# A change to a kernel

A Trainium2 kernel in raw Bass. Each change is traced through the code before it is run; then its result is given, and at the end why.

## The inputs

From the reference program:

~~~python
D_MODEL = 2048
BATCH = 1
SEQ = 256
DEPTH = 1
CHUNK = 64
Q_BLOCK = 128
ATTN_WIDTH = D_MODEL // 2
SSM_WIDTH = D_MODEL - ATTN_WIDTH
N_HEADS = 8
HEAD_DIM = ATTN_WIDTH // (2 * N_HEADS)
V_DIM = 2 * HEAD_DIM
ROT_DIM = HEAD_DIM // 4
ROPE_THETA = 500000.0
SSM_GROUP = 16
N_SSM_GROUPS = SSM_WIDTH // SSM_GROUP
SSM_STATE = 64
D_FF = 256 * ((8 * D_MODEL // 3 + 255) // 256)
IN_COLS = 3 * ATTN_WIDTH + SSM_WIDTH
N_MOD = 9
EPS = 1e-6
NEG_INF = -1e30
kernel_name = "hymba_diffattn_s5_macaron_block"
~~~

The reference program's inputs, by name, type and shape:

~~~text
x: float32 [1, 256, 2048]
c: float32 [1, 2048]
positions: int32 [1, 256]
w_ada: float32 [1, 2048, 18432]
b_ada: float32 [1, 18432]
ffn1_norm: float32 [1, 2048]
ffn1_w1: float32 [1, 2048, 5632]
ffn1_w3: float32 [1, 2048, 5632]
ffn1_w2: float32 [1, 5632, 2048]
mix_norm: float32 [1, 2048]
w_in: float32 [1, 2048, 4096]
q_norm: float32 [1, 64]
k_norm: float32 [1, 64]
lambda_q1: float32 [1, 64]
lambda_k1: float32 [1, 64]
lambda_q2: float32 [1, 64]
lambda_k2: float32 [1, 64]
attn_subln: float32 [1, 128]
ssm_a_re: float32 [1, 64, 64]
ssm_a_im: float32 [1, 64, 64]
ssm_log_dt: float32 [1, 64]
ssm_b_re: float32 [1, 64, 64, 16]
ssm_b_im: float32 [1, 64, 64, 16]
ssm_c_re: float32 [1, 64, 16, 64]
ssm_c_im: float32 [1, 64, 16, 64]
ssm_d: float32 [1, 64, 16]
w_glu: float32 [1, 1024, 1024]
b_glu: float32 [1, 1024]
ssm_out_norm: float32 [1, 1024]
w_out: float32 [1, 2048, 2048]
ffn2_norm: float32 [1, 2048]
ffn2_w1: float32 [1, 2048, 5632]
ffn2_w3: float32 [1, 2048, 5632]
ffn2_w2: float32 [1, 5632, 2048]
~~~

## The kernel

This version passes the check below. Parts that the changes do not touch are left out, as marked.

~~~python
from contextlib import ExitStack
import numpy as np
import concourse.bass as bass
from concourse import mybir
F32 = mybir.dt.float32
F32R = mybir.dt.float32r
I32 = mybir.dt.int32
ACT = mybir.ActivationFunctionType
ALU = mybir.AluOpType
AX = mybir.AxisListType
P = 128
D = 2048
T = 256
TT = T // P
KD = D // P
NB = 512
F = 5632
THIRDS = (4, 4, 3)
AW = 1024
SW = 1024
HEADS = 8
HD = 64
ROT = 16
GROUPS = 64
GC = 16
ST = 64
NT = GROUPS * ST // P
EPS = 1e-6
LAM_INIT = 0.8 - 0.6
ADA_FIRST = 8
ADA_PE_FMA = 4 * ADA_FIRST
NEG = -1e30
MAGIC = 1.5 * 2.0 ** 23
MAGIC16 = 1.5 * 2.0 ** 7
TWO_PI = 2.0 * np.pi
# ... lines 36 to 38 left out
INV_FREQ = [float(v) for v in (np.float32(500000.0) ** (-np.arange(0, 16, 2, dtype=np.float32) / np.float32(16)))]
SIN_SCALE = float(np.nextafter(np.float32(TWO_PI), np.float32(0)))
FFN_QUADS = sum(8 * n + 4 * n for n in THIRDS)
Q_FFN1 = 0
Q_WIN = FFN_QUADS
Q_GLU = Q_WIN + 32
Q_OUT = Q_GLU + 4
Q_FFN2 = Q_OUT + 16
FFN_PAIRS = sum(n + 2 for n in THIRDS)
J_FFN1 = 0
J_WIN = FFN_PAIRS
J_GLU = J_WIN + 4
J_OUT = J_GLU + 1
# ... lines 52 to 55 left out
T_U = T_H2 + 8
T_YG = T_U + 4
T_QK = T_YG + 4
T_A = T_QK + 8
A_FIRST = 4
T_Y2 = T_A + A_FIRST
T_A2 = T_Y2 + 4
T_AO = T_A2 + 2 * HEADS - A_FIRST
T_H3 = T_AO + 4
T_FFN2 = T_H3 + 8
FIRST_STEP = 10
XA_OUT = 24
XA_FFN2 = XA_OUT + 16
SSM_RD = 2
SSM_NF = 11
SMALL_IN = 16 * 17
def hi_count(bank):
    plain = ((T_U, 4), (T_QK, 8), (T_A, A_FIRST), (T_A2, 2 * HEADS - A_FIRST))
    return bank - sum(n for start, n in plain if start < bank)
def a_bank(i):
    return T_A + i if i < A_FIRST else T_A2 + i - A_FIRST
def build(nc, x, c, positions, w_ada, b_ada, ffn1_norm, ffn1_w1, ffn1_w3, ffn1_w2,
# ... lines 78 to 82 left out
    with ctx:
        def sb(name, shape, dt=F32):
            return ctx.enter_context(nc.sbuf_tensor(name, [P] + shape, dt))
        def overlay(first, *specs):
            with ExitStack() as s:
                if first:
                    s.enter_context(nc.sbuf_tensor(f"skip_{specs[0][0]}", [P, first // 4], F32))
                return [s.enter_context(nc.sbuf_tensor(n, [P] + shape, dt)) for n, shape, dt in specs]
        def sem(name):
            return ctx.enter_context(nc.semaphore(name))
        X = sb("X", [TT, D])
# ... lines 94 to 120 left out
        gain_col = sb("gain_col", [2])
        cs_pos = sb("cs_pos", [2, TT, 8])
        early_mask = diag[:].rearrange("p (t k) -> p t k", t=TT)
        (qt,) = overlay(0, ("qt", [8, T], F32))
        (qk_ss,) = overlay(8 * 1024, ("qk_ss", [64], F32))
        (kt,) = overlay(16 * 1024, ("kt", [8, T], F32))
        h_hi = sb("h_hi", [KD, T], F32R)
        h_lo = sb("h_lo", [KD, T], F32R)
        K = 1024
# ... lines 130 to 137 left out
        v_tok, ao, u_tok, q_tok, k_tok, ut = overlay(
            0, ("v_tok", [TT, AW], F32), ("ao", [TT, AW], F32), ("u_tok", [TT, SW], F32),
            ("q_tok", [TT, AW], F32), ("k_tok", [TT, AW], F32), ("ut", [8, T], F32))
# ... lines 141 to 166 left out
        def ps(name, n):
            return ctx.enter_context(nc.psum_tensor(name, [P, n, NB], F32))
        acc_a = ps("acc_a", 2)
        acc_b = ps("acc_b", 2)
        tr = ps("tr", 2)
# ... lines 172 to 184 left out
        tr_written = sem("tr_written")
        tr_hi = sem("tr_hi")
        tr_free = sem("tr_free")
        gate_diag = sem("gate_diag")
        gate_bcast = sem("gate_bcast")
        gate_saved = sem("gate_saved")
# ... lines 191 to 227 left out
        qk_ready = sem("qk_ready")
# ... lines 229 to 246 left out
        C_ARE, C_AIM, C_LDT = 0, 32, 64
        C_COND, C_N1, C_N2, C_N3, C_OUTN, C_SUBLN = 96, 112, 128, 144, 160, 168
        C_BADA = 176
        def wv(w):
            return w[0].rearrange("(k p) n -> p k n", p=P)
# ... lines 252 to 254 left out
        WIN_JOBS = [6, 7, 0, 1, 2, 3, 4, 5]
        x_v = x[0].rearrange("(t p) d -> p t d", p=P)
        out_v = out[0].rearrange("(t p) d -> p t d", p=P)
        def cols512(v, k, n):
            return v[:, 4 * k:4 * k + 4, bass.ds(n * NB, NB)]
        def thirds(q0, j0, t0):
            blk = 0
            for n in THIRDS:
                yield blk, n, q0, q0 + 8 * n, j0, t0
                blk, q0, j0, t0 = blk + n, q0 + 12 * n, j0 + n + 2, t0 + 2 * n
        def looped(eng, n, body):
            body(0)
            if n > 1:
                with eng.Fori(1, n) as i:
                    body(i)
# ... lines 270 to 272 left out
        def ada_up(layer, t, s, i):
            if layer == 1 and t == 0:
                return ADA_UP1[0] + s // 4, 2 * i, s % 4, s // 4, False
            if s < 4 and (layer == 1 or t == 0):
                return (ADA_UP1[t], i, s, 1, True) if layer == 1 else (ADA_UP2, i, s, 0, not isinstance(i, int))
            return None
        def ada_slots(layer, t, s, i):
            slots = ([] if s < 4 else [2 * s - 8, 2 * s - 7]) if t == 0 and isinstance(i, int) else [s]
            return [a for a in (ada_up(layer, t, x, i) for x in slots) if a]
        def ada_down(layer, t, s):
            if layer == 1 and s < 12:
                return ADA_DOWN1[t] + s // 4, 0, s % 4, s // 4 % 2, False
            return None
        def ada_done_up(layer, t, s, i):
            late = 6 if t == 0 and isinstance(i, int) else 4
            if layer == 1 and t == 0:
                if s == late:
                    return [(ADA_UP1[0], 2 * i, 0)]
                if s == 0 and not isinstance(i, int):
                    return [(ADA_UP1[0] - 1, 2 * i, 1)]
            elif s == late and layer == 1:
                return [(ADA_UP1[t], i, 1)]
            elif s == late and t == 0:
                return [(ADA_UP2, i, 0)]
            return []
        def ada_done_down(layer, t, s):
            if layer == 1 and t == 0 and s == 0:
                return [(ADA_UP1[0] + 2 * THIRDS[0] - 1, 0, 1)]
            if layer == 1 and s in (4, 8, min(12, 4 * THIRDS[t] - 1)):
                m = (s + 1) // 4 - 1
                return [(ADA_DOWN1[t] + m, 0, m % 2)]
            return []
        QUADS_IN_H = [{2: 0, 4: 1, 6: 2}, {6: 2}, {6: 2}]
        def attention_steps(s):
            i = A_FIRST + 2 * (s - 1)
            return [i, i + 1] if A_FIRST <= i < 2 * HEADS else []
        def stat(i):
            return small[:, 96 + 8 * (i % 2):104 + 8 * (i % 2)]
        def tile_steps(s):
            if s < FIRST_STEP:
                return []
            return range((s - FIRST_STEP) * NT // (32 - FIRST_STEP), (s + 1 - FIRST_STEP) * NT // (32 - FIRST_STEP))
        block = ctx.enter_context(nc.Block())
        @block.sync
        def _(sp):
            def load_quad(q, di, src):
                if q >= 4 or not isinstance(di, int):
                    sp.wait_ge(split, q - 3 + di)
                elif q == 0:
                    sp.wait_ge(ada_pe, ADA_FIRST)
                else:
                    sp.wait_ge(ada_fma, 12 * ADA_FIRST - 12 + 4 * q)
                sp.dma_start(raw[:, q % 4], src).then_inc(raw_landed[q % 4], 16)
            def load_ada(b, db, k):
                if 4 * b + k >= 4 * ADA_FIRST + 2 or not isinstance(db, int):
                    sp.wait_ge(ada_fma, 4 * (4 * b + k) - 4 - ADA_PE_FMA + 16 * db)
                sp.dma_start(ada[:, k % 2], cols512(ada_v, k, b + db)).then_inc(ada_landed[k % 2], 16)
            def load_first_ada(b):
                for k in range(4):
                    if not isinstance(b, int):
                        if k == 0:
                            sp.wait_ge(ada_pe, b + 0)
                        else:
                            sp.wait_ge(ada_fma, 12 * b + 4 * k - 12)
                    sp.dma_start(raw[:, k], cols512(ada_v, k, b)).then_inc(raw_landed[k], 16)
            def col(src, r0, n, tile, width=P):
                sp.dma_start(rows[r0:r0 + n, tile, 0:width], src).then_inc(small_in, 16)
# ... lines 340 to 363 left out
                        def quads(ss):
                            for s in ss:
                                load_quad(qu + s, 8 * i, cols512((w1, w3)[s // 4], s % 4, blk + i))
# ... lines 367 to 388 left out
            for s in range(32):
                load_quad(Q_WIN + s, 0, cols512(win_v, s % 4, WIN_JOBS[s // 4]))
                if s == 4:
                    sp.wait_ge(tr_free, T_H2 + 8)
                    sp.dma_start(dskip[:], ssm_d.rearrange("a g c -> a (g c)").to_broadcast([P, SW]))\
                        .then_inc(mix_in, 16)
# ... lines 395 to 418 left out
        def _(act):
            def round_quad(q, di):
                act.wait_ge(raw_landed[q % 4], 16 * (ADA_FIRST + q // 4 + 1) + 4 * di)
                if q >= 2 or not isinstance(di, int):
                    act.wait_ge(quads_used, q - 1 + di)
                nc.scalar.activation(w_hi[:, q % 2], raw[:, q % 4], ACT.Copy).then_inc(rounded, 1)
            def save_mod(b, db):
                act.wait_ge(cols_reduced, b + db + 1)
                bank = b % 2 if isinstance(db, int) and b < ADA_FIRST else 0
                nc.scalar.activation(mod[:, bass.ds(4 * b + 4 * db, 4)], misc[:, bank, 0:4], ACT.Copy)\
                    .then_inc(mod_saved, 1)
            def h_norm(base, x_ready_n):
                if x_ready_n:
                    act.wait_ge(x_added, x_ready_n)
                else:
                    act.wait_ge(x_in, 16)
                for t in range(TT):
                    nc.scalar.activation(xs[:, t], X[:, t], ACT.Square, accum_out=ssq[:, t:t + 1]).then_inc(ssum, 1)
            def hi_scaled(bank, m, hi, k0, scale, bias):
                act.wait_ge(tr_written, bank + 1)
                for kk in range(2):
                    k = 2 * m + kk
                    last = nc.scalar.activation(hi[:, k0 + k], tr[:, bank % 2, kk * T:(kk + 1) * T], ACT.Identity,
                                                bias=bias(k), scale=scale(k))
                last.then_inc(tr_hi, 1)
            def hi_plain(bank, dst):
                act.wait_ge(tr_written, bank + 1)
                nc.scalar.activation(dst, tr[:, bank % 2], ACT.Copy).then_inc(tr_hi, 1)
            def h_make(sub, bank0, q0):
                act.wait_ge(coef, sub + 1)
                for m in range(8):
                    if m in QUADS_IN_H[sub]:
                        round_quad(q0 + QUADS_IN_H[sub][m], 0)
                    hi_scaled(bank0 + m, m, h_hi, 0, lambda k: h_scale[:, k:k + 1], lambda k: h_shift[:, k:k + 1])
                round_quad(q0 + 3, 0)
            def hi_gt(bank, dk, b):
                act.wait_ge(tr_written, bank[0] + b + 1 + bank[1])
                nc.scalar.activation(gt_hi[:, bass.ds(4 * dk + 2 * b, 2)].rearrange("p k t -> p (k t)"),
                                     tr[:, b], ACT.Copy).then_inc(tr_hi, 1)
            def save_gate(gg, n):
                act.wait_ge(gate_bcast, gg + 1)
                nc.scalar.activation(gate[:, n * NB:(n + 1) * NB], misc[:, 1], ACT.Copy).then_inc(gate_saved, 1)
            def ffn(layer, q0, j0, t0):
                for t, (blk, n, qu, qd, jp, tb) in enumerate(thirds(q0, j0, t0)):
                    def silu(i):
                        act.wait_ge(quads_used, qu + 4 + 8 * i)
                        if jp or not isinstance(i, int):
                            act.wait_ge(job_read[1], jp + i)
                        nc.scalar.activation(s1[:], acc_a[:], ACT.Silu).then_inc(job_read[0], 1)
                    def up(i):
                        peeled = isinstance(i, int)
                        for s in range(8):
                            if not (t == 0 and peeled and s < 4):
                                round_quad(qu + s, 8 * i)
                            if s == 2 and not peeled:
                                for b in range(2):
                                    hi_gt((tb, 2 * i - 2), i - 1, b)
                            if s == 5:
                                silu(i)
                            for b, db, _ in ada_done_up(layer, t, s - 1, i):
                                save_mod(b, db)
# ... lines 480 to 491 left out
            def save_proj(j):
                act.wait_ge(quads_used, Q_WIN + 4 * j + 4)
                dst = (u_tok, q_tok, k_tok, v_tok)[j // 2][:, :, (j % 2) * NB:(j % 2 + 1) * NB]
                nc.scalar.activation(dst, pairs[j % 2][:], ACT.Copy).then_inc(job_read[j % 2], 1)
            def copy_bank(bank, dst):
                act.wait_ge(tr_written, bank + 1)
                nc.scalar.activation(dst, tr[:, bank % 2], ACT.Copy).then_inc(tr_free, 1)
            for i, (c0, n) in enumerate(((0, 96), (96, 73), (C_BADA, 128), (C_BADA + 128, 16))):
                act.wait_ge(cols_t, i + 1)
                nc.scalar.activation(cols[:, c0:c0 + n], tr[:, i % 2, 0:n], ACT.Copy).then_inc(cols_saved, 1)
                if i == 1:
                    act.wait_ge(cols_saved, 2)
# ... lines 504 to 510 left out
            nc.scalar.activation(sc[:, 5], sc[:, 4], ACT.Abs).then_inc(act_c, 1)
            nc.scalar.activation(sc[:, 6], sc[:, 4], ACT.Sin, scale=-SIN_SCALE).then_inc(act_c, 1)
            act.wait_ge(act_c, 3)
            nc.scalar.activation(sc[:, 7], sc[:, 5], ACT.Sin, scale=-SIN_SCALE, bias=half_pi[:, 0:1])\
# ... lines 515 to 517 left out
            for i in range(8):
                act.wait_ge(cols_t, 4 + i + 1)
                dst = (bt_re, bt_im)[i // 4][:, 2 * (i % 4):2 * (i % 4) + 2].rearrange("p a b -> p (a b)")
                nc.scalar.activation(dst, tr[:, i % 2, 0:256], ACT.Copy).then_inc(cols_saved, 1)
            h_norm(0, 0)
            for b in range(3, ADA_FIRST):
# ... lines 524 to 531 left out
            def step(ins):
                steps[0] += 1
                ins.then_inc(act_c, 1)
            def phase_parts(r):
                kp, xx, yy = parts[r % 2]
                if r >= 2:
                    act.wait_ge(nf_ready, r - 1)
                step(nc.scalar.activation(kp[:], iota_t[:], ACT.Identity, scale=psi[:, r:r + 1], bias=magic[:, 0:1]))
                nc.scalar.activation(xx[:], iota_t[:], ACT.Copy, scale=psi_hi[:, r:r + 1])
                nc.scalar.activation(yy[:], iota_t[:], ACT.Copy, scale=psi_lo[:, r:r + 1])
                act.wait_ge(act_c, steps[0])
                nc.scalar.activation(kp[:], kp[:], ACT.Identity, bias=magic[:, 1:2]).then_inc(parts_ready, 1)
            def angles():
                act.wait_ge(ang_ready, 1)
                nc.scalar.activation(cs_pos[:, 1], ang[:, 0], ACT.Sin, scale=-SIN_SCALE)
                step(nc.scalar.activation(ang[:, 1], ang[:, 0], ACT.Abs))
                act.wait_ge(act_c, steps[0])
                nc.scalar.activation(cs_pos[:, 0], ang[:, 1], ACT.Sin, scale=-SIN_SCALE, bias=half_pi[:, 0:1])\
                    .then_inc(trig_ready, 1)
                act.wait_ge(lam_in, 1)
                nc.scalar.activation(small[:, 2:4], small[:, 0:2], ACT.Exp).then_inc(lam_ex, 1)
            def cos_sin(r):
# ... lines 554 to 562 left out
                act.wait_ge(act_c, steps[0])
                nc.scalar.activation(cs[r % 4][:, 0], ab[:], ACT.Sin, scale=-SIN_SCALE, bias=half_pi[:, 0:1])\
                    .then_inc(cs_ready, 1)
            def gelu(hf):
                act.wait_ge(ysum_ready, hf + 1)
                yv = u_tok[:, :, hf * NB:(hf + 1) * NB]
                nc.scalar.activation(yv, yv, ACT.Gelu_apprx_tanh).then_inc(yg_ready, 1)
            for s in range(33):
                if s >= 4:
                    round_quad(Q_WIN + s, 0)
                if s % 4 == 1 and s > 4:
                    save_proj(s // 4 - 1)
# ... lines 575 to 585 left out
                for r in tile_steps(s - 1):
# ... lines 587 to 590 left out
                    if r == 20:
                        gelu(0)
            round_quad(Q_GLU + 1, 0)
            def squares(w, tok):
                for t in range(TT):
                    if w:
                        act.wait_ge(sq_read, t + 1)
                    nc.scalar.activation(sq[:, t], tok[:, t], ACT.Square).then_inc(sq_ready, 1)
            act.wait_ge(prods, NT)
            squares(0, q_tok)
            gelu(1)
            nc.scalar.activation(mask[:], early_mask, ACT.Copy).then_inc(mask_moved, 1)
            save_proj(7)
            for m in range(4):
                hi_plain(T_YG + m, yt_hi[:, 2 * m:2 * m + 2].rearrange("p k t -> p (k t)"))
            squares(1, k_tok)
            def sigmoid(j):
                act.wait_ge(job_read[j], J_GLU + 1)
                nc.scalar.activation(gsig[j][:], gsig[j][:], ACT.Sigmoid).then_inc(sig_ready, 1)
            round_quad(Q_GLU + 2, 0)
            save_gate(4, 0)
            round_quad(Q_GLU + 3, 0)
            sigmoid(0)
            round_quad(Q_OUT, 0)
            save_gate(5, 1)
            for m in range(8):
                bank, w = T_QK + m, m // 4
                act.wait_ge(tr_written, bank + 1)
                nc.scalar.activation((qt, kt)[w][:, 2 * (m % 4):2 * (m % 4) + 2].rearrange("p k t -> p (k t)"),
                                     tr[:, bank % 2], ACT.Copy, scale=gain_col[:, w:w + 1]).then_inc(tr_free, 1)
                if m % 4 == 3:
                    save_gate(6 + w, 2 + w)
            round_quad(Q_OUT + 1, 0)
            sigmoid(1)
            def exps(i):
                act.wait_ge(mx_ready, i + 1)
                st = stat(i)
                for cc in range(2):
                    last = nc.scalar.activation(pr[:, i % 2, cc], sm[:, i % 2, cc], ACT.Exp, bias=st[:, cc:cc + 1],
                                                accum_out=st[:, 2 + cc:3 + cc])
                last.then_inc(p_ready, 1)
            def output(i):
                h, t = i // 2, i % 2
                act.wait_ge(o_ready, i + 1)
                nc.scalar.activation(o_sq[:, i % 2], tr[:, i % 2, T:T + P], ACT.Square,
                                     accum_out=small[:, 32 + 8 * t + h:33 + 8 * t + h])
                nc.scalar.activation(ao[:, t, h * P:(h + 1) * P], tr[:, i % 2, T:T + P], ACT.Copy).then_inc(tr_free, 1)
            def attend(i):
                if i + 1 < 2 * HEADS:
                    exps(i + 1)
                act.wait_ge(tr_written, a_bank(i) + 1)
                if i >= 2:
                    act.wait_ge(o_ready, i - 1)
                nc.scalar.activation(at[:, i % 2], tr[:, i % 2, 0:T], ACT.Copy).then_inc(at_ready, 1)
                if i not in (0, A_FIRST):
                    output(i - 1)
            exps(0)
            for i in range(A_FIRST):
                attend(i)
                if i == 0:
                    act.wait_ge(y2_ready, 2)
                    for t in range(TT):
                        nc.scalar.activation(y_sq[:, t], u_tok[:, t], ACT.Square, accum_out=ssq[:, t:t + 1])\
                            .then_inc(ssum, 1)
            output(A_FIRST - 1)
            for m in range(4):
                hi_scaled(T_Y2 + m, m, h_hi, 8, lambda k: cols[:, C_OUTN + k:C_OUTN + k + 1],
                          lambda k: small[:, 20:21])
            for s in range(8):
                steps = attention_steps(s)
                if steps:
                    attend(steps[0])
                if s:
                    round_quad(Q_OUT + s + 1, 0)
                if steps:
                    attend(steps[1])
                if attention_steps(s) and attention_steps(s)[-1] == 2 * HEADS - 1:
                    output(2 * HEADS - 1)
            for m in range(4):
                bank = T_AO + m
                act.wait_ge(tr_written, bank + 1)
                nc.scalar.activation(h_hi[:, 2 * m:2 * m + 2].rearrange("p k t -> p (k t)"), tr[:, bank % 2], ACT.Copy,
                                     scale=small[:, 16:17]).then_inc(tr_hi, 1)
            for s in range(9, 16):
                round_quad(Q_OUT + s, 0)
            round_quad(Q_FFN2, 0)
            round_quad(Q_FFN2 + 1, 0)
            h_norm(2, XA_FFN2)
            h_make(2, T_H3, Q_FFN2)
            ffn(2, Q_FFN2, J_FFN2, T_FFN2)
        @block.vector
        def _(dve):
            chain = [0]
            rms = [0]
            added = [0]
            v = nc.vector
            def link(ins):
                chain[0] += 1
                ins.then_inc(dve_c, 1)
                dve.wait_ge(dve_c, chain[0])
            def split_quad(q, di):
                dve.wait_ge(rounded, q + 1 + di)
                if q >= 2 or not isinstance(di, int):
                    dve.wait_ge(quads_used, q - 1 + di)
                v.tensor_tensor(w_lo[:, q % 2], raw[:, q % 4], w_hi[:, q % 2].bitcast(F32), ALU.subtract)\
                    .then_inc(split, 1)
            def ada_quad(b, db, k, buf, strict=False):
                if b < ADA_FIRST:
                    src = raw[:, k]
                    dve.wait_ge(raw_landed[k], 16 * (b + 1))
                else:
                    src = ada[:, k % 2]
                    dve.wait_ge(ada_landed[k % 2], 16 * (2 * (b - ADA_FIRST) + k // 2 + 1) + 32 * db)
                if k == (1 if b < ADA_FIRST else 0) and b >= 2:
                    dve.wait_ge(cols_reduced, b + db if strict else b - 1 + db)
                first = 4 if b < ADA_FIRST else 0
                before = 12 * b - first if b < ADA_FIRST else 16 * b - ADA_PE_FMA
                for kk in range(4):
                    n = 4 * k + kk
                    dst, w, s = acc[:, buf, n % 2], src[:, kk], cond[:, n:n + 1]
                    if n < first + 2:
                        ins = v.tensor_scalar(dst, w, s, None, ALU.mult)
                    else:
                        dve.wait_ge(ada_fma, before + 16 * db + n - 1)
                        ins = v.scalar_tensor_tensor(dst, w, s, dst, ALU.mult, ALU.add)
# ... lines 716 to 719 left out
            def coefficients(sub, norm_c):
                dve.wait_ge(mod_saved, 12 * sub + 8)
                s0 = 48 * sub
                v.tensor_tensor(h_shift[:], mod[:, s0:s0 + 16], cols[:, C_BADA + s0:C_BADA + s0 + 16], ALU.add)
                link(v.tensor_tensor(gate_col[:], mod[:, s0 + 16:s0 + 32],
                                     cols[:, C_BADA + s0 + 16:C_BADA + s0 + 32], ALU.add))
                v.scalar_tensor_tensor(h_scale[:], gate_col[:], 1.0, cols[:, norm_c:norm_c + 16], ALU.add, ALU.mult)\
                    .then_inc(coef, 1)
                dve.wait_ge(coef, sub + 1)
            def inv_rms(ins):
                ins.then_inc(rms_in, 1)
                rms[0] += 1
                dve.wait_ge(rms_out, rms[0])
            def h_norm(ss0, dst, src):
                for t in range(TT):
                    rms[0] += 1
                    dve.wait_ge(rms_out, rms[0])
                    v.tensor_scalar(dst[:, t], src[:, t], rstd[:, t:t + 1], None, ALU.mult).then_inc(xs_ready, 1)
            def lo_scaled(bank, m, hi, lo, k0, scale, bias, tmp):
                dve.wait_ge(tr_hi, hi_count(bank) + 1)
                for kk in range(2):
                    k = 2 * m + kk
                    ins = v.tensor_scalar(tmp[:, m % 2, kk * T:(kk + 1) * T], tr[:, bank % 2, kk * T:(kk + 1) * T],
                                          scale(k), bias(k), ALU.mult, ALU.add)
                link(ins)
                v.tensor_tensor(lo[:, k0 + 2 * m:k0 + 2 * m + 2].rearrange("p k t -> p (k t)"), tmp[:, m % 2],
                                hi[:, k0 + 2 * m:k0 + 2 * m + 2].rearrange("p k t -> p (k t)").bitcast(F32),
                                ALU.subtract).then_inc(tr_free, 1)
            def lo_plain(bank, hi, lo):
                dve.wait_ge(tr_hi, hi_count(bank) + 1)
                v.tensor_tensor(lo, tr[:, bank % 2], hi.bitcast(F32), ALU.subtract).then_inc(tr_free, 1)
            def h_make(sub, bank0, q0):
                for m in range(8):
                    if m in QUADS_IN_H[sub]:
                        split_quad(q0 + QUADS_IN_H[sub][m], 0)
                    lo_scaled(bank0 + m, m, h_hi, h_lo, 0, lambda k: h_scale[:, k:k + 1],
                              lambda k: h_shift[:, k:k + 1], s1)
                split_quad(q0 + 3, 0)
            def lo_gt(bank, dk, b):
                dve.wait_ge(tr_hi, hi_count(bank[0]) + b + 1 + bank[1])
                dst = bass.ds(4 * dk + 2 * b, 2)
                v.tensor_tensor(gt_lo[:, dst].rearrange("p k t -> p (k t)"), tr[:, b],
                                gt_hi[:, dst].rearrange("p k t -> p (k t)").bitcast(F32), ALU.subtract)\
                    .then_inc(tr_free, 1)
            def add_x(pair, pi, job_quads, n, gsem):
                dve.wait_ge(quads_used, job_quads)
                if gsem is not None:
                    dve.wait_ge(gate_saved, gsem)
                if added[0]:
                    dve.wait_ge(x_added, added[0])
# ... lines 770 to 777 left out
            def gate_column(sub, factor):
                dve.wait_ge(mod_saved, 12 * sub + 12)
                s0 = 48 * sub + 32
                link(v.tensor_tensor(gate_col[:], mod[:, s0:s0 + 16], cols[:, C_BADA + s0:C_BADA + s0 + 16], ALU.add))
                v.tensor_scalar(gate_col[:], gate_col[:], factor, None, ALU.mult).then_inc(gate_cols, 1)
            def ffn(layer, q0, j0, t0):
                for t, (blk, n, qu, qd, jp, tb) in enumerate(thirds(q0, j0, t0)):
                    def hidden(i, m):
                        dve.wait_ge(quads_used, qu + 8 + 8 * m)
                        dve.wait_ge(job_read[0], jp + m + 1)
                        dve.wait_ge(tr_written, tb + 2 * m)
                        v.tensor_tensor(g[:], s1[:], acc_b[:], ALU.mult).then_inc(job_read[1], 1)
                    def up(i):
# ... lines 791 to 824 left out
            v.memset(magic[:, 0:1], MAGIC)
            v.memset(gain_col[:], 1.0).then_inc(gain_ones, 1)
            v.memset(magic[:, 1:2], -MAGIC)
            dve.wait_ge(small_in, SMALL_IN)
# ... lines 829 to 882 left out
            def ssm_c(i0):
                dve.wait_ge(const_ready, 2)
                for i in (i0, i0 + 1):
                    dve.wait_ge(cols_t, 12 + i + 1)
                    dst = (c_re_t, c_im_t)[i // 2]
                    sgn = (1.0, -1.0)[i // 2]
                    src = tr[:, i % 2].rearrange("p (r g c) -> p r g c", g=2, c=GC)
                    for h in range(2):
                        hp, hc = slice(64 * h, 64 * h + 64), slice(GC * h, GC * h + GC)
                        ins = v.tensor_scalar(dst[hp, 16 * (i % 2):16 * (i % 2) + 16, hc], src[hp, :, h], sgn, None, ALU.mult)
                    ins.then_inc(c_saved, 1)
# ... lines 894 to 911 left out
            def turn(r):
                dve.wait_ge(bu_ready, r + 1)
                dve.wait_ge(cs_ready, r + 1)
                bu = misc[:, r % 2].rearrange("p (a t) -> p a t", a=2)
                csr = cs[r % 4]
                if r:
                    dve.wait_ge(zin_ready, r)
                v.tensor_tensor(p1[:], csr, bu, ALU.mult)
                v.tensor_tensor(p2[:, 0], csr[:, 0], bu[:, 1], ALU.mult)
                v.tensor_tensor(p2[:, 1], csr[:, 1], bu[:, 0], ALU.mult).then_inc(bu_read, 1)
            def scan_input(r):
                dve.wait_ge(bu_read, r + 1)
                if r == 1:
                    dve.wait_ge(u_scaled, 1)
                if r >= 2:
                    dve.wait_ge(scanned, r - 1)
                zi = zin[r % 2]
                v.tensor_tensor(zi[:, 0], p1[:, 0], p1[:, 1], ALU.add)
                v.tensor_tensor(zi[:, 1], p2[:, 0], p2[:, 1], ALU.subtract).then_inc(zin_ready, 1)
            def scan(r):
                dve.wait_ge(zin_ready, r + 1)
                if r:
                    dve.wait_ge(prods, r)
                rad = ssm_r[:, r:r + 1].to_broadcast([P, T])
                v.tensor_tensor_scan(zz[:, 0], rad, zin[r % 2][:, 0], 0.0, ALU.mult, ALU.add)
                v.tensor_tensor_scan(zz[:, 1], rad, zin[r % 2][:, 1], 0.0, ALU.mult, ALU.add).then_inc(scanned, 1)
            def turn_back(r):
                dve.wait_ge(scanned, r + 1)
                if r >= 2:
                    dve.wait_ge(y_done, r - 1)
                csr, bk = cs[r % 4], back[:, r % 2]
                v.tensor_tensor(bk[:, 0], csr, zz[:], ALU.mult)
                v.tensor_tensor(bk[:, 1, 0], csr[:, 0], zz[:, 1], ALU.mult)
                v.tensor_tensor(bk[:, 1, 1], csr[:, 1], zz[:, 0], ALU.mult).then_inc(prods, 1)
            def add_du(hf):
                dve.wait_ge(y_done, 16 * hf + 16)
                dve.wait_ge(u_scaled, 1)
                for t in range(TT):
                    dst = u_tok[:, t, hf * NB:(hf + 1) * NB]
                    ins = v.tensor_tensor(dst, tr[:, t], dst, ALU.add)
                ins.then_inc(ysum_ready, 1)
# ... lines 953 to 1010 left out
            def sum_squares(w):
                for t in range(TT):
                    dve.wait_ge(sq_ready, 2 * w + t + 1)
                    v.tensor_reduce(ss[:, w, t], sq[:, t].rearrange("p (h d) -> p h d", d=HD), AX.X, ALU.add)\
                        .then_inc(sq_read, 1)
            def rotate(w, tok):
                for t in range(TT):
# ... lines 1018 to 1029 left out
                    if t == 0:
                        link(ins)
                ins.then_inc(qk_ready, 1)
            sum_squares(0)
            for m in range(4):
# ... lines 1035 to 1037 left out
            split_quad(Q_GLU + 2, 0)
            rotate(0, q_tok)
            split_quad(Q_GLU + 3, 0)
            dve.wait_ge(job_read[1], J_WIN + 4)
            rotate(1, k_tok)
            def glu_sum(j):
                dve.wait_ge(quads_used, Q_GLU + 4)
                for t in range(TT):
                    ins = v.tensor_tensor(gsig[j][:, t], pairs[j][:, t], bglu_b[:, j * NB:(j + 1) * NB], ALU.add)
                ins.then_inc(job_read[j], 1)
            def glu_gate(j):
                dve.wait_ge(sig_ready, j + 1)
                yv = u_tok[:, :, j * NB:(j + 1) * NB]
                v.tensor_tensor(yv, yv, gsig[j][:], ALU.mult).then_inc(y2_ready, 1)
            dve.wait_ge(mix2_in, 16 * 13)
            glu_sum(0)
            glu_sum(1)
            glu_gate(0)
            def maxima(i):
                st = stat(i)
                dve.wait_ge(sc_ready, i + 1)
                if i >= 2:
                    dve.wait_ge(p_ready, i - 1)
                for cc in range(2):
                    ins = v.scalar_tensor_tensor(sm[:, i % 2, cc], misc[:, i % 2, cc * T:(cc + 1) * T], HD ** -0.5,
                                                 mask[:, i % 2], ALU.mult, ALU.add)
                ins.then_inc(sc_read, 1)
                dve.wait_ge(sc_read, i + 1)
                link(v.tensor_reduce(st[:, 6:8], sm[:, i % 2], AX.X, ALU.max))
                v.tensor_scalar(st[:, 0:2], st[:, 6:8], -1.0, None, ALU.mult).then_inc(mx_ready, 1)
            def attend(i):
                if i + 1 < 2 * HEADS:
                    maxima(i + 1)
                st = stat(i)
                dve.wait_ge(p_ready, i + 1)
                link(v.reciprocal(st[:, 4:6], st[:, 2:4]))
                if i >= 2:
                    dve.wait_ge(tr_written, a_bank(i - 2) + 1)
                link(v.tensor_tensor(st[:, 5:6], st[:, 5:6], small[:, 4:5], ALU.mult))
                link(v.tensor_scalar(aw[:, i % 2], pr[:, i % 2, 0], st[:, 4:5], None, ALU.mult))
                v.scalar_tensor_tensor(aw[:, i % 2], pr[:, i % 2, 1], st[:, 5:6], aw[:, i % 2], ALU.mult, ALU.add)\
                    .then_inc(a_ready, 1)
            dve.wait_ge(mask_moved, 1)
            maxima(0)
            glu_gate(1)
            for i in range(A_FIRST):
                attend(i)
                if i == 1:
                    h_norm(4, u_tok, u_tok)
                if i >= 2:
                    split_quad(Q_OUT + i - 2, 0)
            for m in range(4):
                lo_scaled(T_Y2 + m, m, h_hi, h_lo, 8, lambda k: cols[:, C_OUTN + k:C_OUTN + k + 1],
                          lambda k: small[:, 20:21], ev_tmp)
            def out_sum(hj):
                add_x(hj % 2, J_OUT + hj // 2, Q_OUT + 2 * hj + 2, hj % 4, 8 if hj < 4 else None)
            for s in range(8):
                steps = attention_steps(s)
                if steps:
                    attend(steps[0])
                if s:
                    split_quad(Q_OUT + s + 1, 0)
                if steps:
                    attend(steps[1])
                if s % 2 == 0 and s:
                    out_sum(s // 2 - 1)
            rms[0] += 1
            dve.wait_ge(rms_out, rms[0])
            for t in range(TT):
                av = ao[:, t].rearrange("p (h d) -> p h d", d=P)
                ins = v.tensor_tensor(av, av, small[:, 32 + 8 * t:40 + 8 * t].unsqueeze(2).to_broadcast([P, 8, P]),
                                      ALU.mult)
            ins.then_inc(ao_ready, 1)
            out_sum(3)
            for m in range(4):
                lo_scaled(T_AO + m, m, h_hi, h_lo, 0, lambda k: small[:, 16:17], lambda k: small[:, 20:21], ev_tmp)
            for s in range(9, 16):
                split_quad(Q_OUT + s, 0)
                if s % 2 == 0:
                    out_sum(s // 2 - 1)
            out_sum(7)
            split_quad(Q_FFN2, 0)
            split_quad(Q_FFN2 + 1, 0)
            coefficients(2, C_N3)
            h_norm(6, xs, X)
# ... lines 1123 to 1125 left out
        def _(pool):
# ... lines 1127 to 1129 left out
            def link(ins):
                chain[0] += 1
                ins.then_inc(pool_c, 1)
                pool.wait_ge(pool_c, chain[0])
            def inv_rms(ready, n, dst, src, width):
                pool.wait_ge(ready, n)
                link(g_.tensor_scalar(dst, src, 1.0 / width, EPS, ALU.mult, ALU.add))
                g_.tensor_tensor(dst, dst, small[:, 64:64 + dst.shape[-1]], ALU.pow).then_inc(rms_out, 1)
            def h_norm(ss0, width):
                for t in range(TT):
                    inv_rms(ssum, ss0 + t + 1, rstd[:, t:t + 1], ssq[:, t:t + 1], width)
            def gate_groups(sub, first=0, end=4):
                pool.wait_ge(gate_cols, sub + 1)
                for n in range(first, end):
                    gg = 4 * sub + n
                    if gg:
                        pool.wait_ge(gate_bcast, gg)
                    for j in range(4):
                        k = 4 * n + j
                        ins = g_.tensor_scalar(diag[:, j * P:(j + 1) * P], ident[:], gate_col[:, k:k + 1], None, ALU.mult)
                    ins.then_inc(gate_diag, 1)
            g_.memset(small[:, 64:96], -0.5)
# ... lines 1152 to 1164 left out
            def phase(r):
                kp, xx, yy = parts[r % 2]
                if r >= 2:
                    pool.wait_ge(cs_ready, r - 1)
                pool.wait_ge(parts_ready, r + 1)
                link(g_.tensor_tensor(nf[:, r % 2], kp[:], xx[:], ALU.subtract))
                link(g_.tensor_tensor(nf[:, r % 2], nf[:, r % 2], yy[:], ALU.subtract))
                g_.tensor_scalar(nf[:, r % 2], nf[:, r % 2], 0.5, -0.5, ALU.min, ALU.max).then_inc(nf_ready, 1)
            phase(0)
            phase(1)
            pool.wait_ge(mix_in, 16)
            pool.wait_ge(tr_written, T_U + 4)
            for t in range(TT):
                ins = g_.tensor_tensor(u_tok[:, t], u_tok[:, t], dskip[:], ALU.mult)
# ... lines 1179 to 1197 left out
        def _(pe):
            mm = nc.tensor.matmul
            def quad(q, di, hi, lo, k0, pair, start, stop, middle=None):
                pe.wait_ge(split, q + 1 + di)
                r = q % 2
                for kk in range(4):
                    if kk == 2 and middle:
                        middle()
                    for t in range(TT):
                        st, sp_ = start and kk == 0, stop and kk == 3
                        bank = pairs[pair][:, t]
                        lh, ll = hi[:, k0 + kk, t * P:(t + 1) * P], lo[:, k0 + kk, t * P:(t + 1) * P]
                        mm(bank, lh, w_hi[:, r, kk], start=st, stop=False)
                        mm(bank, lh, w_lo[:, r, kk], start=False, stop=False)
                        last = mm(bank, ll, w_hi[:, r, kk], start=False, stop=sp_)
                last.then_inc(quads_used, 1)
            def transposes(bank, dbank, b, src):
                if isinstance(dbank, int) and bank + dbank < 2:
                    pass
                else:
                    pe.wait_ge(tr_free, bank - 1 + dbank)
                for kk in range(2):
                    for t in range(TT):
                        last = nc.tensor.transpose(tr[:, b, kk * T + t * P:kk * T + (t + 1) * P], src(kk, t), ident[:])
                last.then_inc(tr_written, 1)
            def rows_to_cols(bank0, n, tok, xs_n, srcsem, first=0):
                pe.wait_ge(srcsem, xs_n)
                for m in range(first, n):
                    transposes(bank0 + m, 0, (bank0 + m) % 2,
                               lambda kk, t: tok[:, t, (2 * m + kk) * P:(2 * m + kk + 1) * P])
            def first_quad(b):
                if b >= 2:
                    pe.wait_ge(mod_saved, b - 1)
                pe.wait_ge(raw_landed[0], 16 * (b + 1))
                for kk in range(4):
                    for j in range(4):
                        last = mm(misc[:, b % 2, j:j + 1], raw[:, 0, kk, j * P:(j + 1) * P], cond[:, kk:kk + 1],
                                  start=(kk + j == 0), stop=False)
                last.then_inc(ada_pe, 1)
            def reduce_ada(b, db, buf):
                first = isinstance(db, int) and b < ADA_FIRST
                if not first:
                    pe.wait_ge(mod_saved, b + db)
                pe.wait_ge(ada_sum, b + 1 + db)
                for j in range(4):
                    last = mm(misc[:, b % 2 if first else 0, j:j + 1], acc[:, buf, 0, j * P:(j + 1) * P], ones[:, 0:1],
                              start=not first, stop=(j == 3 or not first))
                last.then_inc(cols_reduced, 1)
            def spread_gate(gg):
                pe.wait_ge(gate_diag, gg + 1)
                if gg:
                    pe.wait_ge(gate_saved, gg)
                mm(misc[:, 1], ones[:], diag[:], start=True, stop=True).then_inc(gate_bcast, 1)
            def ffn(layer, q0, j0, t0, xs_n):
                for t, (blk, n, qu, qd, jp, tb) in enumerate(thirds(q0, j0, t0)):
                    def hidden_t(m):
                        pe.wait_ge(job_read[1], jp + m + 1)
                        for b in range(2):
                            transposes(tb + b, 2 * m, b, lambda kk, tt: g[:, tt, (2 * b + kk) * P:(2 * b + kk + 1) * P])
                    def up(i):
                        peeled = isinstance(i, int)
                        for s in range(8):
                            if s % 4 == 0 and (jp or not peeled):
                                pe.wait_ge(job_read[s // 4], jp + i)
                            if t == 0 and peeled and s < 4:
                                pe.wait_ge(tr_free, t0 - 8 + 2 * s + 2)
                            quad(qu + s, 8 * i, h_hi, h_lo, 4 * (s % 4), s // 4, s % 4 == 0, s % 4 == 3)
                            if s == 0 and not peeled:
# ... lines 1266 to 1271 left out
                    for s in range(4 * n):
# ... lines 1273 to 1277 left out
                        if s == n - 1:
                            pe.wait_ge(tr_free, tb + 2 * n)
                        elif s == 0:
                            pe.wait_ge(tr_free, tb + 2 * n - 2)
                        quad(qd + s, 0, gt_hi, gt_lo, 4 * k, j % 2, k == 0, k == n - 1)
                        if s == 0:
# ... lines 1284 to 1289 left out
            for i, n in enumerate((96, 73, 128, 16)):
                if i >= 2:
                    pe.wait_ge(cols_saved, i - 1)
                nc.tensor.transpose(tr[:, i % 2, 0:n], rows[0:n, i], ident[0:n, 0:n]).then_inc(cols_t, 1)
            pe.wait_ge(cond_r, 1)
            first_quad(0)
# ... lines 1296 to 1323 left out
            def drive(r):
                if r >= 2:
                    pe.wait_ge(bu_read, r - 1)
                p0, k = 32 * (r % 4), r // 4
                for e, bt in enumerate((bt_re, bt_im)):
                    last = mm(misc[:, r % 2, e * T:(e + 1) * T], bt[p0:p0 + 32, k], ut[p0:p0 + 32, k],
                              start=True, stop=True, tile_position=(p0, 0))
                last.then_inc(bu_ready, 1)
            def read_out(r):
                if r == 16:
                    pe.wait_ge(ysum_ready, 1)
                pe.wait_ge(s_ready, r + 1)
                for t in range(TT):
                    for e, ct in enumerate((c_re_t, c_im_t)):
                        last = mm(tr[:, t, 32 * (r % 16):32 * (r % 16) + 32], back[:, r % 2, e, 0, t * P:(t + 1) * P],
                                  ct[:, r], start=(e == 0), stop=(e == 1))
                last.then_inc(y_done, 1)
            for s in range(32):
# ... lines 1342 to 1344 left out
                if j == 0:
                    pe.wait_ge(tr_free, T_H2 + 2 * k + 2)
                steps = list(tile_steps(s))
                def middle():
                    if steps:
                        if steps[0]:
                            read_out(steps[0] - 1)
                        if len(steps) > 1 and steps[1] + 2 < NT:
                            drive(steps[1] + 2)
                if steps and steps[0] + 2 < NT:
                    drive(steps[0] + 2)
                quad(Q_WIN + s, 0, h_hi, h_lo, 4 * k, j % 2, k == 0, k == 3, middle)
                if s < 2:
                    rows_to_cols(T_H2, 6 + 2 * s, xs, 4, xs_ready, 4 + 2 * s)
                if s == 8:
                    rows_to_cols(T_U, 4, u_tok, J_WIN + 1, job_read[1])
                    pe.wait_ge(tr_free, T_U + 4)
                    drive(0)
                    drive(1)
                if len(steps) > 1:
                    read_out(steps[0])
            read_out(NT - 1)
            rows_to_cols(T_YG, 4, u_tok, 2, yg_ready)
            for s in range(4):
                j, k = s // 2, s % 2
                if k == 0:
                    pe.wait_ge(job_read[j], J_GLU)
                if j == 0:
                    pe.wait_ge(tr_free, T_YG + 2 * k + 2)
                quad(Q_GLU + s, 0, yt_hi, yt_lo, 4 * k, j, k == 0, k == 1)
                if s == 0:
                    spread_gate(4)
            spread_gate(5)
            rows_to_cols(T_QK, 4, q_tok, 1, qk_ready)
            spread_gate(6)
            rows_to_cols(T_QK + 4, 4, k_tok, 2, qk_ready)
            spread_gate(7)
            pe.wait_ge(tr_free, T_QK + 8)
            pe.wait_ge(gate_saved, 8)
            def scores(i):
                h, t = i // 2, i % 2
                if i >= 2:
                    pe.wait_ge(sc_read, i - 1)
                for cc in range(2):
                    c0 = HD * cc
                    if cc:
                        pe.wait_ge(sc_half, i + 1)
                    mm(misc[:, i % 2, cc * T:(cc + 1) * T], qt[c0:c0 + HD, h, t * P:(t + 1) * P],
                       kt[c0:c0 + HD, h], start=True, stop=True, tile_position=(c0, 0))\
                        .then_inc((sc_half, sc_ready)[cc], 1)
            def heads_out(i):
                pe.wait_ge(at_ready, i + 1)
                for kk in range(2):
                    last = mm(tr[:, i % 2, T:T + P], at[:, i % 2, kk * P:(kk + 1) * P],
                              v_tok[:, kk, (i // 2) * P:(i // 2 + 1) * P], start=(kk == 0), stop=(kk == 1))
                last.then_inc(o_ready, 1)
            def attend(i):
                if i + 2 < 2 * HEADS:
                    scores(i + 2)
                pe.wait_ge(a_ready, i + 1)
                pe.wait_ge(tr_free, a_bank(i) if i == A_FIRST else a_bank(i) - 1)
                for kk in range(2):
                    last = nc.tensor.transpose(tr[:, i % 2, kk * P:(kk + 1) * P], aw[:, i % 2, kk * P:(kk + 1) * P],
                                               ident[:])
                last.then_inc(tr_written, 1)
                if i not in (0, A_FIRST):
                    heads_out(i - 1)
            scores(0)
            scores(1)
            for i in range(A_FIRST):
                attend(i)
            heads_out(A_FIRST - 1)
            pe.wait_ge(tr_free, T_Y2)
            rows_to_cols(T_Y2, 2, u_tok, 6, xs_ready)
            for s in range(16):
                hj, k = s // 2, 2 * (1 - s // 8) + s % 2
                if s % 2 == 0:
                    pe.wait_ge(job_read[hj % 2], J_OUT + hj // 2)
                if hj == 4:
                    pe.wait_ge(tr_free, T_AO + 2 * (s - 8) + 2)
                if s == 1:
                    rows_to_cols(T_Y2, 4, u_tok, 6, xs_ready, 2)
                if hj == 0:
                    pe.wait_ge(tr_free, T_Y2 + 2 * s + 2)
                steps = attention_steps(s)
                quad(Q_OUT + s, 0, h_hi, h_lo, 4 * k, hj % 2, s % 2 == 0, s % 2 == 1,
                     (lambda: attend(steps[0])) if steps else None)
                if steps:
                    attend(steps[1])
                    if steps[1] == 2 * HEADS - 1:
                        heads_out(steps[1])
                if s == 7:
                    pe.wait_ge(tr_free, T_AO)
                    rows_to_cols(T_AO, 4, ao, 1, ao_ready)
            rows_to_cols(T_H3, 4, xs, 8, xs_ready)
            ffn(2, Q_FFN2, J_FFN2, T_FFN2, 8)
_INS = ["x", "c", "positions", "w_ada", "b_ada", "ffn1_norm", "ffn1_w1", "ffn1_w3", "ffn1_w2", "mix_norm", "w_in",
# ... lines 1442 to 1444 left out
def kernel(**inputs):
# ... lines 1446 to 1451 left out
    for name in _INS:
        a = _np.ascontiguousarray(inputs[name])
        arrays[f"in_{name}"] = a
        args.append(nc.dram_tensor(f"in_{name}", a.shape, _mybir.dt.from_np(a.dtype), kind="ExternalInput").ap())
    args.append(nc.dram_tensor("out_x", (1, T, D), _mybir.dt.float32, kind="ExternalOutput").ap())
# ... lines 1457 to 1460 left out
~~~

## The check

Each version is built for the chip and then run in the instruction-level simulator with its race detector on. The run must end, and the outputs must be finite and agree with the reference within bounds. A version can fail by a data race, a semaphore race, a deadlock, NaN or inf, wrong values, a read of memory that it has not written, or a refusal by the build. The simulator fills memory that was never written with NaN and refuses most reads of bytes that still belong to an earlier tile.

## Change 1, to the kernel above

~~~diff
--- before.py
+++ after.py
@@ -610,18 +610,18 @@
             round_quad(Q_GLU + 2, 0)
             save_gate(4, 0)
             round_quad(Q_GLU + 3, 0)
+            save_gate(5, 1)
+            def copy_qk(w):
+                for m in range(4):
+                    bank = T_QK + 4 * w + m
+                    act.wait_ge(tr_written, bank + 1)
+                    nc.scalar.activation((qt, kt)[w][:, 2 * m:2 * m + 2].rearrange("p k t -> p (k t)"),
+                                         tr[:, bank % 2], ACT.Copy, scale=gain_col[:, w:w + 1]).then_inc(tr_free, 1)
+            copy_qk(0)
             sigmoid(0)
-            round_quad(Q_OUT, 0)
-            save_gate(5, 1)
-            for m in range(8):
-                bank, w = T_QK + m, m // 4
-                act.wait_ge(tr_written, bank + 1)
-                nc.scalar.activation((qt, kt)[w][:, 2 * (m % 4):2 * (m % 4) + 2].rearrange("p k t -> p (k t)"),
-                                     tr[:, bank % 2], ACT.Copy, scale=gain_col[:, w:w + 1]).then_inc(tr_free, 1)
-                if m % 4 == 3:
-                    save_gate(6 + w, 2 + w)
-            round_quad(Q_OUT + 1, 0)
-            sigmoid(1)
+            save_gate(6, 2)
+            copy_qk(1)
+            save_gate(7, 3)
             def exps(i):
                 act.wait_ge(mx_ready, i + 1)
                 st = stat(i)
@@ -635,9 +635,11 @@
                 nc.scalar.activation(o_sq[:, i % 2], tr[:, i % 2, T:T + P], ACT.Square,
                                      accum_out=small[:, 32 + 8 * t + h:33 + 8 * t + h])
                 nc.scalar.activation(ao[:, t, h * P:(h + 1) * P], tr[:, i % 2, T:T + P], ACT.Copy).then_inc(tr_free, 1)
-            def attend(i):
+            def attend(i, aside=None):
                 if i + 1 < 2 * HEADS:
                     exps(i + 1)
+                if aside:
+                    aside()
                 act.wait_ge(tr_written, a_bank(i) + 1)
                 if i >= 2:
                     act.wait_ge(o_ready, i - 1)
@@ -645,8 +647,12 @@
                 if i not in (0, A_FIRST):
                     output(i - 1)
             exps(0)
+            sigmoid(1)
             for i in range(A_FIRST):
-                attend(i)
+                if i >= 2:
+                    attend(i, lambda: round_quad(Q_OUT + i - 2, 0))
+                else:
+                    attend(i)
                 if i == 0:
                     act.wait_ge(y2_ready, 2)
                     for t in range(TT):
@@ -659,11 +665,10 @@
             for s in range(8):
                 steps = attention_steps(s)
                 if steps:
-                    attend(steps[0])
-                if s:
+                    attend(steps[0], lambda: round_quad(Q_OUT + s + 1, 0))
+                    attend(steps[1])
+                elif s:
                     round_quad(Q_OUT + s + 1, 0)
-                if steps:
-                    attend(steps[1])
                 if attention_steps(s) and attention_steps(s)[-1] == 2 * HEADS - 1:
                     output(2 * HEADS - 1)
             for m in range(4):
@@ -1065,9 +1070,7 @@
                 dve.wait_ge(sc_read, i + 1)
                 link(v.tensor_reduce(st[:, 6:8], sm[:, i % 2], AX.X, ALU.max))
                 v.tensor_scalar(st[:, 0:2], st[:, 6:8], -1.0, None, ALU.mult).then_inc(mx_ready, 1)
-            def attend(i):
-                if i + 1 < 2 * HEADS:
-                    maxima(i + 1)
+            def weights(i):
                 st = stat(i)
                 dve.wait_ge(p_ready, i + 1)
                 link(v.reciprocal(st[:, 4:6], st[:, 2:4]))
@@ -1081,7 +1084,8 @@
             maxima(0)
             glu_gate(1)
             for i in range(A_FIRST):
-                attend(i)
+                maxima(i + 1)
+                weights(i)
                 if i == 1:
                     h_norm(4, u_tok, u_tok)
                 if i >= 2:
@@ -1094,11 +1098,14 @@
             for s in range(8):
                 steps = attention_steps(s)
                 if steps:
-                    attend(steps[0])
+                    weights(steps[0])
+                    maxima(steps[1])
                 if s:
                     split_quad(Q_OUT + s + 1, 0)
                 if steps:
-                    attend(steps[1])
+                    weights(steps[1])
+                    if steps[1] + 1 < 2 * HEADS:
+                        maxima(steps[1] + 1)
                 if s % 2 == 0 and s:
                     out_sum(s // 2 - 1)
             rms[0] += 1
@@ -1372,15 +1379,12 @@
                 if j == 0:
                     pe.wait_ge(tr_free, T_YG + 2 * k + 2)
                 quad(Q_GLU + s, 0, yt_hi, yt_lo, 4 * k, j, k == 0, k == 1)
-                if s == 0:
-                    spread_gate(4)
-            spread_gate(5)
-            rows_to_cols(T_QK, 4, q_tok, 1, qk_ready)
+                if s < 3:
+                    spread_gate(4 + s) if s < 2 else rows_to_cols(T_QK, 4, q_tok, 1, qk_ready)
             spread_gate(6)
             rows_to_cols(T_QK + 4, 4, k_tok, 2, qk_ready)
             spread_gate(7)
             pe.wait_ge(tr_free, T_QK + 8)
-            pe.wait_ge(gate_saved, 8)
             def scores(i):
                 h, t = i // 2, i % 2
                 if i >= 2:
@@ -1410,6 +1414,7 @@
                 if i not in (0, A_FIRST):
                     heads_out(i - 1)
             scores(0)
+            pe.wait_ge(gate_saved, 8)
             scores(1)
             for i in range(A_FIRST):
                 attend(i)
~~~

### Trace

1. Hunks in order.
- ACT prologue: `save_gate(5, 1)` moves ahead of `sigmoid(0)`. The copies become `copy_qk(0)` and `copy_qk(1)` around `sigmoid(0)` and `save_gate(6, 2)`. `round_quad(Q_OUT)`, `round_quad(Q_OUT + 1)` and `sigmoid(1)` leave (tr, qt, kt, misc bank 1, gate, w_hi).
- ACT `attend` gains `aside`, run between `exps(i+1)` and the wait on tr_written.
- ACT: `sigmoid(1)` follows `exps(0)`; Q_OUT and Q_OUT+1 are rounded at i = 2 and 3.
- ACT s loop: the rounding moves inside the first attend.
- DVE: `attend` splits into `maxima` and `weights`, and their order changes in the s loop (sm, st, aw).
- PE: spread_gate(5) goes after GLU quad 1, the Q transposes after GLU quad 2.
- PE: the wait `gate_saved, 8` moves between `scores(0)` and `scores(1)`.

2. Is every quad still rounded once, in order? `round_quad(Q_OUT + i - 2, 0)` at i = 2, 3 gives Q_OUT and Q_OUT+1. `attention_steps(0)` has i = 2, outside 4..15, so s = 0 rounds nothing. s = 1..6 have steps [4,5]..[14,15] and round Q_OUT+2..Q_OUT+7; s = 7 has no steps and takes `elif s`, Q_OUT+8. Then `range(9, 16)` starts at Q_OUT+9. DVE splits in the same sequence. The lambdas run inside the call, so i and s are current.

3. Can PE stall in the GLU part? After GLU0, spread_gate(4) needs gate_diag 5. ACT's `round_quad(Q_GLU + 2)` needs quads_used Q_GLU+1, met by GLU0; then save_gate(4) makes gate_saved 5. After GLU1, spread_gate(5) needs gate_diag 6 and gate_saved 5. Pool's producing order is left out; by the printed helper, group 5 needs gate_bcast 5, which PE has already given. ACT's round of GLU+3 needs GLU1 done, and save_gate(5) needs gate_bcast 6: both precede GLU2 on PE.

4. GLU2 needs split Q_GLU+3, which DVE gives before `rotate(0, q_tok)`. `rows_to_cols(T_QK, 4, q_tok, 1, qk_ready)` waits on rotate(0), which DVE runs before `split_quad(Q_GLU + 3, 0)`. Transposes m = 2, 3 need tr_free T_QK+1 and T_QK+2, given by copy_qk(0). ACT reaches it without needing GLU3. GLU3 then needs split Q_GLU+4, from rounded GLU+3 and quads_used Q_GLU+2: available. Part of rotate is left out. No cycle shows.

5. sigmoid(0) waits for job_read[0] at J_GLU+1, from glu_sum(0), which needs quads_used Q_GLU+4. PE reaches GLU3 once the four Q banks have been issued, helped by copy_qk(0), which ACT has issued before sigmoid(0). Next, spread_gate(6) needs gate_saved 6, from save_gate(5). save_gate(6) gets gate_bcast 7. K transposes 4 and 5 need tr_free T_QK+3 and +4, both from copy_qk(0); 6 and 7 need T_QK+5 and +6 from copy_qk(1). spread_gate(7) needs gate_saved 7. All close.

6. Do increments of tr_free mix between DVE and ACT? GLU s = 1 waits `tr_free, T_YG + 2 * k + 2` = T_YG+4 with k = 1, so all DVE releases precede the Q transposes, and thus ACT's releases. No ambiguous count.

7. PSUM sharing: pairs[1] has an open group over GLU2 and GLU3 while transposes run. These write tr, other banks; the Trainium skill confines a `first_mm` clear to the bank written. spread_gate uses `misc[:, 1]`, a 2 KiB bank of its own.

8. Does scores(0) collide with save_gate(7)? scores(0) writes `misc[:, 0]`; save_gate reads `misc[:, 1]`. The skill's PSUM page makes collisions a matter of bank and quadrant, so different banks are safe. scores(1) is behind gate_saved 8. Bank 0's earlier drive data was read by turn(30); read_out and the long semaphore chain come after `prods`. Closed.

9. gain_col: copy_qk(0) reads `gain_col[:, w:w + 1]` as scale. Previously this followed sigmoid(0), hence glu_sum(0), hence `dve.wait_ge(mix2_in, 16 * 13)`. Now that edge is absent for w = 0. If gain_col's load counts on mix2_in and nothing else reached ACT, this would be a race. The memset announces `gain_ones`, but the loading DMA is left out, as are prepare_attention and part of rotate. ACT does pass angles(), with `ang_ready` and `lam_in`, long before; inputs of those may sit on the same semaphore, in which case the full count was already observed. It stays open as a risk, not a finding.

10. qt and kt overlay h_hi and h_lo: qt is 8 KiB at offset 0, kt 8 KiB at 16 KiB, the start of h_lo. Their writes follow tr_written after GLU2, so all mixer input quads have completed on PE. The save into gate group 1 follows the first feed-forward's additions by a long chain. Closed.

11. sigmoid(1) after exps(0): exps(0) needs maxima(0), which DVE issues before glu_gate(1). glu_gate(1) waits for sig_ready 2, so ACT is not blocked by DVE. Could pr overlay gsig[1]? The earlier code also left exps(0) and glu_gate(1) unordered, since both followed maxima(0); a passing race check therefore rules that overlap out. y2_ready 2 then follows glu_gate(1), before ACT's squares.

12. Attention, first trips: DVE does maxima(1), weights(0), and so on; i = 2 does maxima(3), weights(2), split Q_OUT. ACT at i = 2 runs exps(3), which needs mx_ready 4, already issued, then rounds Q_OUT (quads_used Q_OUT-1, met). No loop.

13. s = 1: weights(4) needs p_ready 5, exps(4) in attend(3). maxima(5) needs scores(5), issued in PE attend(3). ACT attend(4): exps(5), then round Q_OUT+2, needing quads_used Q_OUT+1 from PE s = 0. DVE splits, then weights(5), then maxima(6), with scores(6) from PE attend(4) inside quad Q_OUT+1. That quad's split came at i = 3. PE attend(5) needs sc_read 6 from maxima(5) and a_ready 6. Closed.

14. s = 2: round Q_OUT+3 needs quads_used Q_OUT+2; PE finishes quad Q_OUT+1 once a_ready 5 arrives, from weights(4). maxima(8) needs scores(8), in PE attend(6), which needs sc_read 7 and a_ready 7. out_sum(0) follows and precedes PE s = 4. Last: s = 6 does weights(14), maxima(15), split, weights(15), and skips maxima(16).

15. Reuse: maxima(n) waits p_ready n-1, so exps(n-2) has released sm and the bias columns. exps(n) overwrites pr and st[2:4] only after maxima(n), which follows weights(n-2); in the s loop weights(n-1)'s links or maxima(n)'s own lie between. aw is guarded by `tr_written, a_bank(i - 2) + 1`. Closed.

16. Weighing: the printed order closes without a cycle, and counts match. The riskiest new access is copy_qk(0) on gain_col ahead of the mix2_in path, with its load unseen; among printed accesses it is scores(0), closed by the separate misc bank. The forecast is a pass, with a data race over gain_col as the main alternative.

Verdict before the run: it passes the check (chance of passing: 70 in 100).

### Result

The version passed the check.

## Why change 1 passed

A near version deadlocked:

~~~text
DeadlockException: Deadlock detected!
simulate(): machine quiescent with 37 timeline(s) still parked — deadlock:
  core 0 I-11736: parked on SemWait { wait: SyncWait { sync_type: semaphore, id: 165, ant_name: Some("a_ready"), wait_mode: sem_ge_imm, wait_value: Some(1), wait_reg: None }, receive_overhead_ns: 12 }
  core 0 I-2420: parked on SemWait { wait: SyncWait { sync_type: semaphore, id: 163, ant_name: Some("mx_ready"), wait_mode: sem_ge_imm, wait_value: Some(2), wait_reg: None }, receive_overhead_ns: 8 }
[cut]
~~~

From that version to this one:

~~~diff
--- before.py
+++ after.py
@@ -648,8 +648,7 @@
                     output(i - 1)
             exps(0)
+            sigmoid(1)
             for i in range(A_FIRST):
-                if i == 0:
-                    attend(i, lambda: sigmoid(1))
-                elif i >= 2:
+                if i >= 2:
                     attend(i, lambda: round_quad(Q_OUT + i - 2, 0))
                 else:
~~~

The fragile place is `sigmoid(1)`, which this change moves into the attention prologue. The deciding rule comes from the code: each engine issues its stream in order, so an increment must not stand behind a wait that needs it. On the Vector engine `maxima(0)` is followed by `glu_gate(1)`, which waits `dve.wait_ge(sig_ready, j + 1)`, that is 2; `maxima(1)` and `weights(0)` come only afterwards.

The near version ran `sigmoid(1)` as the aside of `attend(0)`, after `exps(i + 1)`. `exps(1)` waits for `mx_ready` 2, which `maxima(1)` would give, but `maxima(1)` stood behind `glu_gate(1)`, waiting for that same sigmoid. The message fits: I-2420 is parked on `mx_ready` 2, and I-11736 on `a_ready` 1, which `weights(0)` would give. The parked `sig_ready` wait is likely among the cut lines.

Here `sigmoid(1)` directly follows `exps(0)`. `exps(0)` needs only `mx_ready` 1, from `maxima(0)` ahead of `glu_gate(1)`, so `sig_ready` reaches 2 and `maxima(1)` can run. In the earlier passing kernel `sigmoid(1)` stood before `exps(0)`, which protected the same order.

On a chip. No chip run of this version is shown, and a pass in the simulator leaves that open.

The trace in hindsight. The forecast was right. Step 11 decided it: it places `maxima(0)` before `glu_gate(1)` and sees that the Scalar engine can reach `sigmoid(1)`. It does not spell out the next link, `exps(1)` on `maxima(1)` behind `glu_gate(1)`, and step 16 names `gain_col` and `scores(0)` as the risks instead. The result settles the open doubt of step 9: the race detector reported nothing on `gain_col`. Steps 3, 4 and 9 rested partly on left-out lines: Pool's gate order, `rotate`, and the load of `gain_col`.

To carry over. When an increment is moved later on one engine's queue, check that it still precedes, on that queue, every wait whose producer stands behind that increment's consumer on the other engine; here `sigmoid(1)` must precede `exps(1)`.
